# A change to a kernel

A Trainium2 kernel in Tile. Each change is traced through the code before it is run; then its result is given, and at the end why.

## The inputs

From the reference program:

~~~python
D_MODEL = 1024
BATCH = 1
SEQ = 1024
DEPTH = 2
DEC_BATCH = 1
DEC_SEQ = 32
PAST_LEN = 1024
CHUNK = 64
PLE_DIM = 256
N_MIXERS = 2
N_SSD = (DEPTH + 1) // 2
N_MLA = DEPTH // 2
EPS = 1e-6
SSD_D_INNER = 2 * D_MODEL
SSD_HEAD_DIM = 64
SSD_HEADS = SSD_D_INNER // SSD_HEAD_DIM
SSD_GROUPS = 8
SSD_HPG = SSD_HEADS // SSD_GROUPS
SSD_STATE = 128
SSD_CONV_W = 4
SSD_CONV_DIM = SSD_D_INNER + 2 * SSD_GROUPS * SSD_STATE
SSD_IN = SSD_D_INNER + SSD_CONV_DIM + SSD_HEADS
SSD_CHUNK = CHUNK
MLA_HEADS = 16
MLA_NOPE = 64
MLA_ROPE = 32
MLA_V = 64
MLA_Q_LORA = 384
MLA_KV_LORA = 256
MLA_QK = MLA_NOPE + MLA_ROPE
MLA_WIDTH = MLA_HEADS * MLA_V
MLA_IN = MLA_Q_LORA + MLA_KV_LORA + MLA_ROPE + MLA_WIDTH
ROPE_BASE = 10000.0
Q_BLOCK = 128
kernel_name = "hybrid_ssd_mla_streaming_step"
F32 = jnp.float32
~~~

The reference program's inputs, by name, type and shape:

~~~text
x_prompt: float32 [1, 1024, 1024]
x_sample: float32 [1, 32, 1024]
cache_conv: float32 [1, 1, 3, 4096]
state_ssm: float32 [1, 1, 32, 64, 128]
cache_kv_latent: float32 [1, 1, 1024, 256]
cache_k_rope: float32 [1, 1, 1024, 32]
p_prompt: float32 [2, 1, 1024, 256]
p_sample: float32 [2, 1, 32, 256]
ln_w: float32 [2, 1024]
ssd_in_w: float32 [1, 1024, 6176]
ssd_conv_w: float32 [1, 4, 4096]
ssd_conv_b: float32 [1, 4096]
ssd_dt_bias: float32 [1, 32]
ssd_A_log: float32 [1, 32]
ssd_D: float32 [1, 32]
ssd_norm_w: float32 [1, 2048]
ssd_out_w: float32 [1, 2048, 1024]
mla_in_w: float32 [1, 1024, 1696]
mla_q_a_norm: float32 [1, 384]
mla_q_b_w: float32 [1, 384, 1536]
mla_kv_a_norm: float32 [1, 256]
mla_kv_b_w: float32 [1, 256, 2048]
mla_q_nope_norm: float32 [1, 64]
mla_q_rope_norm: float32 [1, 32]
mla_k_nope_norm: float32 [1, 64]
mla_k_rope_norm: float32 [1, 32]
mla_out_w: float32 [1, 1024, 1024]
ple_up_w: float32 [2, 256, 1024]
ple_norm_w: float32 [2, 1024]
ple_gate_w: float32 [2, 1024, 1024]
~~~

## The kernel

This version passes the check below. Parts that the changes do not touch are left out, as marked.

~~~python
import math
from contextlib import ExitStack
import numpy as np
import concourse.bass as bass
import concourse.tile as tile
from concourse import mybir
F32 = mybir.dt.float32
F32R = mybir.dt.float32r
AF = mybir.ActivationFunctionType
ALU = mybir.AluOpType
AX = mybir.AxisListType
EPS = 1e-6
BIG = 2.0 ** 100
P = 128
# ... lines 15 to 18 left out
T = 1056
HB = [(0, 528), (528, 528)]
SCALE = 96.0 ** -0.5
# ... lines 22 to 31 left out
PV, NPV = _pv_layout()
def layout(inp):
    f = lambda a: np.ascontiguousarray(np.asarray(a), dtype=np.float32)
    g = {k: np.asarray(v) for k, v in inp.items()}
    A = {}
# ... lines 37 to 41 left out
    cols = []
# ... lines 43 to 66 left out
    put("qn", np.tile(g["mla_q_nope_norm"][0], 2)[:, None])
    put("kn", np.tile(g["mla_k_nope_norm"][0], 2)[:, None])
    swap = lambda v: np.concatenate([v[16:], v[:16]])
    put("qr", np.tile(g["mla_q_rope_norm"][0], 4)[:, None])
# ... lines 71 to 87 left out
    qh = qb.reshape(3, P, 16, 96)
# ... lines 89 to 103 left out
    bd = np.zeros((3, P, P), np.float32)
    bd[0] = np.kron(np.eye(2), np.ones((64, 64)))
    bd[1] = np.kron(np.eye(4), np.ones((32, 32)))
# ... lines 107 to 112 left out
    A["cosT"] = f(np.tile(cT, (4, 1)))
    A["sinT"] = f(np.tile(sT, (4, 1)))
# ... lines 115 to 141 left out
def rsqrt(nc, c, out, ps, scale, eps):
    nc.scalar.activation(out, ps, AF.Ln, bias=eps, scale=scale)
    nc.scalar.activation(out, out, AF.Exp, scale=-0.5)
def sigmoid(nc, out, x):
    nc.scalar.activation(out, x, AF.Exp, scale=-1.0)
    nc.vector.tensor_scalar(out, out, 1e30, None, op0=ALU.min)
    nc.scalar.activation(out, out, AF.Ln, bias=1.0)
    nc.scalar.activation(out, out, AF.Exp, scale=-1.0)
def load_weight(c, src, nk, m, scale=None):
    nc = c.nc
    raw = c.wp.tile([P, nk, m], F32, tag="wraw", name="wraw")
    nc.sync.dma_start(raw, src)
    if scale is not None:
        ws = c.wp.tile([P, nk, m], F32, tag="wraw", name="wsc")
        nc.gpsimd.tensor_tensor(ws, raw, bc_last(scale, m), op=ALU.mult)
        raw = ws
    wh = c.wp.tile([P, nk, m], F32R, tag="wh", name="wh")
    wl = c.wp.tile([P, nk, m], F32R, tag="wl", name="wl")
    nc.scalar.activation(wh, raw, AF.Copy)
    nc.gpsimd.tensor_tensor(wl, raw, wh.bitcast(F32), op=ALU.subtract)
    return wh, wl
def gemm(c, ps, w, acts, sl, m=P, first=True, last=True):
    wh, wl = w
    n = len(acts)
    for k, (ah, al) in enumerate(acts):
        a, b = ah[:, sl], al[:, sl]
        for i, (ww, aa) in enumerate(((wh, a), (wh, b), (wl, a))):
            c.nc.tensor.matmul(ps, ww[:, k, :m], aa, start=first and k == 0 and i == 0, stop=last and k == n - 1 and i == 2)
# ... lines 170 to 172 left out
    (eng_l or nc.vector).tensor_tensor(l, x, h.bitcast(F32), op=ALU.subtract)
def pvc(c, name, i=0, n=1, rows=P):
    o, _ = PV[name]
    return c.pv[:rows, o + i : o + i + n]
def phase_ssd(c, ctx):
    nc, tc, I, O = c.nc, c.tc, c.I, c.O
    es = ExitStack()
    hnp = es.enter_context(tc.tile_pool(name="hn", bufs=1))
    hn = []
    mm = es.enter_context(tc.tile_pool(name="ps_mm", bufs=3, space=bass.MemoryType.PSUM))
    pt = es.enter_context(tc.tile_pool(name="ps_tr", bufs=2, space=bass.MemoryType.PSUM))
    py = es.enter_context(tc.tile_pool(name="ps_y", bufs=1, space=bass.MemoryType.PSUM))
    pst = es.enter_context(tc.tile_pool(name="ps_st", bufs=1, space=bass.MemoryType.PSUM))
    pn = es.enter_context(tc.tile_pool(name="ps_n", bufs=1, space=bass.MemoryType.PSUM))
    for j in range(3):
        hh, hl = [], []
        for k in range(8):
            hh.append(hnp.tile([P, TILES1[j][1]], F32R, tag=f"hh{j}", name=f"hh{j}_{k}", bufs=8))
            hl.append(hnp.tile([P, TILES1[j][1]], F32R, tag=f"hl{j}", name=f"hl{j}_{k}", bufs=8))
        hn.append((hh, hl))
    with tc.tile_pool(name="xin", bufs=2) as xp:
        for j, (o, n) in enumerate(TILES1):
# ... lines 195 to 197 left out
            sq = xp.tile([P, 8, n], F32, tag="sq", name=f"sq{j}", bufs=1)
# ... lines 199 to 212 left out
    def mblock(wsrc, m, evac):
        w = load_weight(c, wsrc, 8, m)
        for j, (o, n) in enumerate(TILES1):
            ps = mm.tile([P, 512], F32, tag="mm", name="mm")
            acts = list(zip(hn[j][0], hn[j][1]))
# ... lines 218 to 228 left out
    with tc.tile_pool(name="dt", bufs=1) as dp:
# ... lines 230 to 234 left out
        e, w, w2, pp = t("e"), t("w"), t("w2"), t("pp")
        nc.scalar.activation(e, xr, AF.Abs)
        nc.scalar.activation(e, e, AF.Exp, scale=-1.0)
# ... lines 238 to 244 left out
        nc.vector.scalar_tensor_tensor(pp, pp, 1.0, w, op0=ALU.add, op1=ALU.mult)
# ... lines 246 to 248 left out
        nc.vector.scalar_tensor_tensor(dtv, pp, 2.0, xr, op0=ALU.mult, op1=ALU.add)
# ... lines 250 to 282 left out
    wk = es.enter_context(tc.tile_pool(name="work", bufs=1))
# ... lines 284 to 311 left out
    def scan_group(g, S):
# ... lines 313 to 318 left out
        for ch in range(9):
# ... lines 320 to 332 left out
            tr = pt.tile([P, 512], F32, tag="tr", name="tr")
# ... lines 334 to 338 left out
            xd = wk.tile([P, 256], F32, tag="xd", name="xd", bufs=2)
            xe = wk.tile([P, 256], F32, tag="xe", name="xe", bufs=2)
            bt = wk.tile([P, 128], F32, tag="bt", name="bt", bufs=2)
            cbm = wk.tile([P, 128], F32, tag="cbm", name="cbm", bufs=2)
            hs = slice(4 * g, 4 * g + 4)
            nc.vector.tensor_tensor(xd[:L].rearrange("p (h q) -> p h q", q=64), xv, bc_last(tokT[:L, ch, 4 * g : 4 * g + 4], 64), op=ALU.mult)
            nc.vector.tensor_tensor(xe[:L].rearrange("p (h q) -> p h q", q=64), xv, bc_last(tokT[:L, ch, 64 + 4 * g : 64 + 4 * g + 4], 64), op=ALU.mult)
            nc.scalar.activation(bt[:L], tr[:L, 256:384], AF.Copy)
            nc.vector.tensor_tensor(cbm[:L, :L], tr[:L, 384 : 384 + L], c.tri[:L, :L], op=ALU.mult)
            dm = wk.tile([P, 4, 128], F32, tag="dm", name="dm", bufs=2)
            for h in range(4):
                nc.vector.tensor_scalar(dm[:L, h, :L], ab[:L, h, :L], tokT[:L, ch, 32 + 4 * g + h : 33 + 4 * g + h], 0.0, op0=ALU.subtract, op1=ALU.min)
            ex = wk.tile([P, 4, 128], F32, tag="ex", name="ex", bufs=2)
            nc.scalar.activation(ex[:L, :, :L], dm[:L, :, :L], AF.Exp)
            nc.vector.tensor_tensor(ex[:L, :, :L], ex[:L, :, :L], bc_mid(cbm[:L, :L], 4), op=ALU.mult)
            yp = py.tile([P, 2, 2, 128], F32, tag="y", name="yp")
            if hT is not None:
# ... lines 356 to 360 left out
            st = pst.tile([P, 512], F32, tag="st", name="st")
            nc.tensor.matmul(st[:, :256], bt[:L], xe[:L], start=True, stop=True)
            hN = wk.tile([P, 256], F32, tag="hT", name="hT", bufs=3)
            if hT is None:
                nc.vector.tensor_copy(hN, st[:, :256])
            else:
                hm = wk.tile([P, 256], F32, tag="hm", name="hm")
                nc.gpsimd.tensor_tensor(hm.rearrange("p (h q) -> p h q", q=64), hT.rearrange("p (h q) -> p h q", q=64),
                                        bc_last(cd_all[:, hs, ch], 64), op=ALU.mult)
                nc.vector.tensor_tensor(hN, hm, st[:, :256], op=ALU.add)
            yo = ys[j][:, :, oy : oy + L]
            if hT is None:
                nc.vector.tensor_copy(yo, yp[:, :, 0, :L])
            else:
                t1 = wk.tile([P, 2, 128], F32, tag="t1", name="t1")
                nc.vector.tensor_tensor(t1[:, :, :L], yp[:, :, 1, :L], eb[:, :, :L], op=ALU.mult)
                nc.vector.tensor_tensor(yo, yp[:, :, 0, :L], t1[:, :, :L], op=ALU.add)
            hT = hN
            if ch in (2, 5, 8):
                o, n = TILES1[j]
                for b in range(2):
                    yb = ys[j][:, b, :n]
                    nc.vector.scalar_tensor_tensor(yb, S["x"][b][:, o : o + n], pvc(c, "D", 2 * g + b), yb, op0=ALU.mult, op1=ALU.add)
        nc.scalar.dma_start(O["ssm_o"][1][:, 256 * g : 256 * g + 256], hT)
    def finish(g, S, j):
        o, n = TILES1[j]
        y = S["y"][j]
        sq = wk.tile([P, 2, 384], F32, tag="sq", name="ysq")
        nc.scalar.activation(sq[:, :, :n], y[:, :, :n], AF.Square)
        ss = wk.tile([P, 384], F32, tag="yss", name="yss")
        nc.gpsimd.tensor_tensor(ss[:, :n], sq[:, 0, :n], sq[:, 1, :n], op=ALU.add)
        ps = pn.tile([P, 512], F32, tag="n", name="psy")
        nc.tensor.matmul(ps[:, :n], c.ones, ss[:, :n], start=True, stop=True)
        r = wk.tile([P, 384], F32, tag="yr", name="yr")
        rsqrt(nc, c, r[:, :n], ps[:, :n], 1.0 / 256, c.eps)
        for b in range(2):
            yb = y[:, b, :n]
            nc.vector.scalar_tensor_tensor(yb, yb, pvc(c, "snw", 2 * g + b), r[:, :n], op0=ALU.mult, op1=ALU.mult)
# ... lines 399 to 402 left out
    Ss = [{} for _ in range(9)]
# ... lines 404 to 406 left out
    def x_block(g, b):
        Ss[g].setdefault("x", []).append(conv_block(I["inW"][6 * g + 2 + b], 2 * g + b))
# ... lines 409 to 433 left out
    es.close()
# ... lines 435 to 437 left out
    return c.ps.tile([P, 2, 512], F32, tag="mm2", name=name, bufs=3)
def gemm2(c, ps, w, acts, kofs=0, nk=None, m=P, first=True, last=True):
    for a in range(2):
        gemm(c, ps[:m, a, :264], w, acts, slice(264 * a, 264 * a + 264), m, first, last)
def sumsq(c, pool, x, acc, first, wt=None):
    nc = c.nc
    if first:
        nc.scalar.activation(acc, x, AF.Square)
    else:
        sq = wt("sq") if wt else pool.tile([P, 528], F32, tag="sq", name="sq", bufs=2)
        nc.scalar.activation(sq, x, AF.Square)
        nc.gpsimd.tensor_tensor(acc, acc, sq, op=ALU.add)
def norm_r(c, pool, acc, n, tag):
    nc = c.nc
    ps = c.ps.tile([P, 2, 512], F32, tag="n2", name="n2", bufs=1)
# ... lines 453 to 455 left out
    rsqrt(nc, c, pair(r), ps[:, :, :264], 1.0 / n, c.eps)
    return r
def phase_out(c, src_d, W, nkb, res, hpool, tmp, ypool, half_done):
    nc = c.nc
    hs, rs = [], []
    for hf, (o, n) in enumerate(HB):
        acts = []
        for k in range(nkb):
# ... lines 464 to 468 left out
            acts.append((yh, yl))
        row = []
        acc = tmp.tile([P, 528], F32, tag="acc", name="acc", bufs=2)
        for m in range(8):
            ps = mm2(c, "pso")
            for u in range(nkb // 8):
                w = load_weight(c, W[m][:, 8 * u : 8 * u + 8], 8, P)
                gemm2(c, ps, w, acts[8 * u : 8 * u + 8], first=u == 0, last=u == nkb // 8 - 1)
# ... lines 477 to 479 left out
            nc.vector.tensor_tensor(pair(h), ps[:, :, :264], pair(xr), op=ALU.add)
# ... lines 481 to 483 left out
            sumsq(c, tmp, h, acc, m == 0)
            row.append((hh, hl))
        hs.append(row)
        rs.append(norm_r(c, tmp, acc, 1024, "r"))
    return hs, rs
def phase_ple(c, i, hs, rs, tmp, ppool, emit):
    nc, I = c.nc, c.I
    pact = []
    for hf, (o, n) in enumerate(HB):
        row = []
        for k in range(2):
# ... lines 495 to 497 left out
            pl = ppool.tile([P, 528], F32R, tag="pL", name="pL", bufs=4)
            split(c, ph, pl, raw)
            row.append((ph, pl))
        pact.append(row)
    for m in range(8):
        wu = load_weight(c, I[f"upW{i}"][m], 2, P)
        wg = load_weight(c, I[f"gateW{i}"][m], 8, P, scale=pvc(c, f"plen{i}", 0, 8))
        for hf in range(2):
# ... lines 506 to 508 left out
            nc.scalar.activation(pair(u), pu[:, :, :264], AF.Copy)
            pg = mm2(c, "pg")
            gemm2(c, pg, wg, hs[hf])
            t1 = ppool.tile([P, 528], F32, tag="t1", name="t1", bufs=2)
            nc.vector.tensor_tensor(pair(t1), pg[:, :, :264], pair(rs[hf]), op=ALU.mult)
            sigmoid(nc, t1, t1)
            nc.vector.tensor_tensor(u, t1, u, op=ALU.mult)
            hr = ppool.tile([P, 528], F32, tag="hr", name="hr", bufs=1)
            hh, hl = hs[hf][m]
            nc.gpsimd.tensor_tensor(hr, hh.bitcast(F32), hl.bitcast(F32), op=ALU.add)
            nc.vector.tensor_tensor(u, u, hr, op=ALU.add)
            emit(m, hf, u)
def phase_mla_in(c, h1s, r1, tmp, st):
    nc, tc, I, O = c.nc, c.tc, c.I, c.O
    def wt(name):
        return tmp.tile([P, 528], F32, tag="w", name=name, bufs=12)
    def mblock(wsrc, m, evac):
        w = load_weight(c, wsrc, 8, m, scale=pvc(c, "lnw1", 0, 8))
# ... lines 527 to 530 left out
    def latent(nblk, wofs, n, wname, done):
        raws = [[None] * nblk for _ in range(2)]
        accs = [None, None]
        for b in range(nblk):
            def ev(hf, ps, b=b):
                raw = wt("lraw")
                nc.vector.tensor_tensor(pair(raw), ps, pair(r1[hf]), op=ALU.mult)
                if b == 0:
                    accs[hf] = tmp.tile([P, 528], F32, tag="acc", name="acc", bufs=2)
                sumsq(c, tmp, raw, accs[hf], b == 0, wt)
                raws[hf][b] = raw
            mblock(I["miW"][wofs + b], P, ev)
        for hf in range(2):
            r = norm_r(c, tmp, accs[hf], n, "rl")
            for b in range(nblk):
                raw = raws[hf][b]
                nc.vector.scalar_tensor_tensor(raw, raw, pvc(c, wname, b), r, op0=ALU.mult, op1=ALU.mult)
                done(b, hf, raw)
    def split_to(pairs, cols, x, xs):
        h, l = pairs
        hv, lv = h[:, cols], l[:, cols]
        nc.scalar.activation(hv, x[:, xs], AF.Copy)
        nc.vector.tensor_tensor(lv, x[:, xs], hv.bitcast(F32), op=ALU.subtract)
    def kv_done(b, hf, x):
# ... lines 555 to 557 left out
        split_to(st.latp[b], slice(o, o + n), x, slice(0, n))
        if hf == 1:
            split_to(st.lats[b], slice(1024, 1056), x, slice(496, 528))
            nc.gpsimd.tensor_copy(st.latn[:, b], x[:, 496:528])
    latent(2, 0, 256, "kvan", kv_done)
    def ev_kr(hf, ps):
        cs = slice(528 * hf, 528 * hf + 528)
        kraw, kswp, ksq, krr = (wt(n)[:32] for n in ("kraw", "kswp", "ksq", "krr"))
        cosk, sink = wt("cosk")[:32], wt("sink")[:32]
        nc.sync.dma_start(cosk, I["cosT"][:32, cs])
        nc.sync.dma_start(sink, I["sinT"][:32, cs])
        nc.vector.tensor_tensor(pair(kraw), ps, pair(r1[hf][:32]), op=ALU.mult)
        nc.scalar.activation(ksq, kraw, AF.Square)
        pn = c.ps.tile([P, 2, 512], F32, tag="n2", name="n2", bufs=1)
        for a in range(2):
            nc.tensor.matmul(pn[:32, a, :264], c.bd32[:32, :32], ksq[:, 264 * a : 264 * a + 264], start=True, stop=True)
        rsqrt(nc, c, pair(krr), pn[:32, :, :264], 1.0 / 32, c.eps[:32])
        nc.sync.dma_start(kswp[0:16], kraw[16:32])
        nc.sync.dma_start(kswp[16:32], kraw[0:16])
        nc.vector.scalar_tensor_tensor(cosk, kraw, pvc(c, "krn", rows=32), cosk, op0=ALU.mult, op1=ALU.mult)
        nc.vector.scalar_tensor_tensor(sink, kswp, pvc(c, "krs", rows=32), sink, op0=ALU.mult, op1=ALU.mult)
        nc.vector.tensor_tensor(cosk, cosk, sink, op=ALU.add)
        nc.vector.tensor_tensor(cosk, cosk, krr, op=ALU.mult)
        nc.sync.dma_start(O["kr_o"][:, cs], cosk)
        nc.sync.dma_start(c.kr_d[0][:, cs], cosk)
    mblock(I["krW"], 32, ev_kr)
    latent(3, 2, 384, "qan", lambda b, hf, x: split_to(st.qan[b], slice(528 * hf, 528 * hf + 528), x, slice(0, 528)))
    for b in range(8):
        def ev(hf, ps, b=b):
            gh = wt("gh")
            nc.vector.tensor_tensor(pair(gh), ps, pair(r1[hf]), op=ALU.mult)
            th = wt("gt")
            sigmoid(nc, th, gh)
# ... lines 591 to 652 stand in the diff
    todo = [(p, a) for p in range(8) for a in range(3)]
    def unit():
        if todo:
# ... lines 656 to 662 stand in the diff
        nc.sync.dma_start(krn[32 * q : 32 * q + 32, 1024:1056], c.kr_d[0][:, 1024:1056])
    latt = sp.tile([P, 9, 256], F32, name="latt")
    nc.sync.dma_start(latt[:, 0:8], I["latt"])
    unit()
# ... lines 667 to 673 stand in the diff
        w = load_weight(c, I["qbN"][v], 3, 256)
        ps = bank("psq")
        for k in range(3):
            ah, al = st.qan[k]
            for i, (a, w_) in enumerate(((ah, w[0]), (al, w[0]), (ah, w[1]))):
# ... lines 679 to 685 stand in the diff
    nc.vector.tensor_reduce(rr[:, 1], sq[:, :, 64:96], axis=AX.X, op=ALU.add)
    rsqrt(nc, c, rr[:, 0], rr[:, 0], 1.0 / 64, c.eps[:32])
    rsqrt(nc, c, rr[:, 1], rr[:, 1], 1.0 / 32, c.eps[:32])
    wq = sp.tile([32, 96], F32, name="wq")
    nc.sync.dma_start(wq, I["wq32"])
    cs = sp.tile([32, 64], F32, name="cs")
    nc.sync.dma_start(cs, I["cs32"])
    nc.vector.tensor_tensor(qs[:, :, 64:96], qs[:, :, 64:96], bc_last(rr[:, 1], 32), op=ALU.mult)
    nc.vector.tensor_tensor(qs[:, :, 64:96], qs[:, :, 64:96], bc_mid(wq[:, 64:96], 16), op=ALU.mult)
    t = sp.tile([32, 16, 32], F32, name="qt")
# ... lines 696 to 705 stand in the diff
    unit()
    qrt = sp.tile([96, 512], F32R, name="qrt")
    pq = bank("pq")
    for h in range(16):
        nc.tensor.transpose(pq[:96, 32 * h : 32 * h + 32], q3[:, h].rearrange("p a d -> p (a d)"), c.ident[:32, :32])
    nc.scalar.activation(qrt, pq[:96], AF.Copy)
    nc.vector.tensor_tensor(qrt[32:64], pq[32:64], qrt[32:64].bitcast(F32), op=ALU.subtract)
    qnt = [[sp.tile([P, 4, 64 * b + 64], F32R, name=f"qnt{b}{i}") for i in range(2)] for b in range(2)]
    for b in range(2):
        for q_ in qnt[b]:
            nc.gpsimd.memset(q_.bitcast(F32), 0.0)
    pq2 = bank("pq2")
    for p in range(8):
        nc.tensor.transpose(pq2[:, 32 * p : 32 * p + 32], qn[:, 2 * p : 2 * p + 2].rearrange("p a d -> p (a d)"), c.ident[:32, :32])
    pqv = pq2[:, :256].rearrange("p (a q) -> p a q", q=32)
    for par in range(2):
        r = parts(par)
        for b in range(2):
            col = slice(64 * b + 32 * par, 64 * b + 32 * par + 32)
            dst = qnt[b][0][r, :, col]
            nc.scalar.activation(dst, pqv[r, b::2], AF.Copy)
            nc.vector.tensor_tensor(qnt[b][1][r, :, col], pqv[r, b::2], dst.bitcast(F32), op=ALU.subtract)
    pl_ = bank("plat")
    for b in range(2):
# ... lines 730 to 756 stand in the diff
        for b in range(2):
            nc.sync.dma_start(sg[:, b], c.sg_d[2 * g + b][:, 1024:1056])
        for q0, nt in ((0, 4), (4, 4), (8, 1)):
            L = 128 if nt == 4 else 32
            ptp = bank("ptp").rearrange("p (a n) -> p a n", a=4)
            for t in range(nt):
                nc.tensor.transpose(ptp[:L, t], ppf[:, 128 * (q0 + t) : 128 * (q0 + t) + L], c.ident)
            if q0 == 4:
                nc.vector.tensor_copy(pt[:L, q0 : q0 + nt], ptp[:L, :nt])
            else:
                nc.scalar.activation(pt[:L, q0 : q0 + nt], ptp[:L, :nt], AF.Copy)
        yield
        po = bank("po")
# ... lines 770 to 782 stand in the diff
        for b in range(2):
            for k in range(2):
                nc.tensor.matmul(pz[:, 64 * b : 64 * b + 64], wv[:, k, 128 * b : 128 * b + 128],
                                 ut[:, 128 * k + 64 * b : 128 * k + 64 * b + 64], start=k == 0, stop=k == 1)
        os_ = sp.tile([P, 2, 32], F32, tag="os", name="os", bufs=2)
        pzv = pz[:, :128].rearrange("p (b q) -> p b q", b=2)
        for par in range(2):
            r = parts(par)
            nc.vector.tensor_tensor(os_[r], pzv[r, :, 32 * par : 32 * par + 32], sg[r], op=ALU.mult)
        for b in range(2):
            nc.sync.dma_start(c.o_d[2 * g + b][:, 1024:1056], os_[:, b])
    for g in range(4):
        pp, mx = scores(g)
# ... lines 796 to 801 stand in the diff
    es.close()
ST_PIECES = [
    (0, 0, 512), (0, 512, 512), (1, 128, 384), (1, 512, 512), (2, 256, 256), (2, 512, 512),
# ... lines 805 to 812 stand in the diff
    krt = ap_.tile([P, 1024], F32, tag="op", name="krt")
# ... lines 814 to 820 stand in the diff
        for par in range(2):
            gp, rw = gap_rows(par, i), rope_rows(par, i)
            nc.gpsimd.dma_start(qk["qh"][par][gp], I["qka"][0])
            nc.gpsimd.dma_start(qk["kh"][par][gp], I["qka"][1])
            nc.gpsimd.memset(qk["ql"][par][gp].bitcast(F32), 0.0)
            nc.gpsimd.memset(qk["kl"][par][gp].bitcast(F32), 0.0)
# ... lines 827 to 875 stand in the diff
        for t in range(8):
            ps = c.ps.tile([P, 512], F32, tag="mm", name="psv", bufs=2)
            ts_ = slice(128 * t, 128 * t + 128)
            for k in range(2):
                ah, al = st.latp[k]
                for i, (a, w) in enumerate(((ah, wv[0]), (al, wv[0]), (ah, wv[1]))):
                    nc.tensor.matmul(ps[:, :256], a[:, ts_], w[:, k], start=k == 0 and i == 0, stop=k == 1 and i == 2)
            pv_ = ps[:, :256].rearrange("p (a b d) -> p a b d", a=2, b=2)
            if t in V32:
                vf = ap_.tile([P, 2, 3, 64], F32, tag="vf", name="vf", bufs=len(V32))
                nc.gpsimd.memset(vf[:, :, 1], 1.0)
                nc.scalar.activation(vf[:, :, 0::2], pv_, AF.Copy)
                out.append((vf,))
                continue
            vh = ap_.tile([P, 2, 3, 64], F32R, tag="vh", name="vh", bufs=8 - len(V32))
            vl = ap_.tile([P, 2, 3, 64], F32R, tag="vl", name="vl", bufs=8 - len(V32))
            nc.gpsimd.memset(vh[:, :, 1].bitcast(F32), 1.0)
            nc.gpsimd.memset(vl[:, :, 1].bitcast(F32), 0.0)
            vd = vh[:, :, 0::2]
            nc.scalar.activation(vd, pv_, AF.Copy)
            nc.vector.tensor_tensor(vl[:, :, 0::2], pv_, vd.bitcast(F32), op=ALU.subtract)
            out.append((vh, vl))
        return out
    def row_max(i, par):
        qk = bufs[i]
        qh, ql, kh, kl = (qk[n][par] for n in ("qh", "ql", "kh", "kl"))
        mrow = gap_rows(par, i).start + 10
        mx = ap_.tile([P, 16], F32, tag="mx", name="mx", bufs=2)
        for b in range(8):
            n = max(256, 128 * (b + 1))
            ng, w = (1, n) if n <= 512 else (2, n // 2)
            for a in range(ng):
                ps = c.ps.tile([P, 512], F32, tag="s1", name="s1", bufs=2)
                nc.tensor.matmul(ps[:, :w], qh[:, 128 * b : 128 * b + 128], kh[:, a * w : a * w + w], start=True, stop=True)
                col = b if b < 4 else 2 * b + a
                nc.vector.tensor_reduce(mx[:, col : col + 1], ps[:, : (w if b else 128)], axis=AX.X, op=ALU.max)
        nc.vector.tensor_reduce(mx[:, 4:8], mx[:, 8:16].rearrange("p (a b) -> p a b", b=2), axis=AX.X, op=ALU.max)
        pm = c.ps.tile([P, 512], F32, tag="mm", name="pm", bufs=2)
        nc.tensor.transpose(pm[:8, :128], mx[:, 0:8], c.ident)
        mr = ap_.tile([8, 128], F32R, tag="mr", name="mr", bufs=2)
        nc.scalar.activation(mr, pm[:8, :128], AF.Copy, scale=-1.0)
        nc.gpsimd.dma_start(ql[mrow : mrow + 1, :], mr)
# ... lines 918 to 924 stand in the diff
            q = slice(q0, q0 + n)
            for t, (a_, b_) in enumerate(((kh, qh), (kh, ql), (kl, qh))):
                nc.tensor.matmul(ps[:, :n], a_[:, ks], b_[:, q], start=t == 0, stop=t == 2)
# ... lines 928 to 938 stand in the diff
            l1 = vs[0][:, 64 * par : 64 * par + 128]
            if j in V32:
                nc.tensor.matmul(ob, l1, pf[:, lo:n], start=first, stop=last, skip_group_check=True)
                continue
            if idx in H_ACT:
                nc.scalar.activation(ph[:, :n], pf[:, :n], AF.Copy)
            else:
                nc.vector.tensor_copy(ph[:, :n], pf[:, :n])
            nc.vector.tensor_tensor(pl[:, :n], pf[:, :n], ph[:, :n].bitcast(F32), op=ALU.subtract)
            l2, m2 = (vs[1][:, 0:64], 64) if par == 0 else (vs[1][:, 64:192], 128)
            nc.tensor.matmul(ob, l1, ph[:, :n], start=first, stop=False, skip_group_check=True)
            nc.tensor.matmul(ob, l1, pl[:, :n], start=False, stop=False, skip_group_check=True)
            nc.tensor.matmul(ob[:m2], l2, ph[:, :n], start=False, stop=last, skip_group_check=True)
# ... lines 952 to 982 stand in the diff
        nc.sync.dma_start(c.o_d[p][:, :1024], opair)
    es.close()
def build(tc, nc, I, O, dbg=None, ngroups=8, upto=9):
    c = Ctx()
    c.tc, c.nc, c.I, c.O, c.ngroups = tc, nc, I, O, ngroups
    dbg = dbg or {}
    ctx = ExitStack()
    with ctx:
        cp = ctx.enter_context(tc.tile_pool(name="const", bufs=1))
        c.wp = ctx.enter_context(tc.tile_pool(name="wts", bufs=2))
        c.dp = ctx.enter_context(tc.tile_pool(name="dscr", bufs=1, space=bass.MemoryType.DRAM))
        def scratch(name, shape):
            return [c.dp.tile(shape[1:], F32, name=f"{name}{i}") for i in range(shape[0])]
        c.y_d = scratch("y_d", [16, P, T])
        c.h1_d = scratch("h1_d", [8, P, T])
        c.sg_d = scratch("sg_d", [8, P, T])
        c.o_d = scratch("o_d", [8, P, T])
        c.kr_d = scratch("kr_d", [1, 32, T])
# ... lines 1001 to 1005 left out
        bd = cp.tile([P, 2, P], F32, name="bd")
        nc.sync.dma_start(bd, I["bd"])
        c.bd64, c.bd32 = bd[:, 0], bd[:, 1]
        c.eps = cp.tile([P, 1], F32, name="eps")
        nc.vector.memset(c.eps, EPS)
# ... lines 1011 to 1015 left out
        def stop():
            for e in reversed(opened):
                e.close()
        def pool(name, side="left", **kw):
            e = ExitStack()
            opened.append(e)
            return e.enter_context(tc.tile_pool(name=name, bufs=1, side=side, reuse_waits="tile", **kw)), e
        c.ps, ps_es = pool("psA", space=bass.MemoryType.PSUM)
        hp, hp_es = pool("hp", "right")
        tmp, tmp_es = pool("tmpA")
        yp, yp_es = pool("yp")
        c.ybufs = 16
        hs, rs = phase_out(c, c.y_d, I["outW"], 16, I["xres"], hp, tmp, yp, None)
        yp_es.close()
        h1p, h1_es = pool("h1p")
        pp, pp_es = pool("pp")
        h1s = [[None] * 8 for _ in range(2)]
        accs = [None, None]
        def emit0(m, hf, h1):
# ... lines 1035 to 1039 left out
            if m == 0:
                accs[hf] = tmp.tile([P, 528], F32, tag="acc", name="acc1", bufs=2)
            sumsq(c, tmp, h1, accs[hf], m == 0)
        phase_ple(c, 0, hs, rs, tmp, pp, emit0)
        if upto < 3:
            return stop()
        pp_es.close()
        hp_es.close()
        mp, mp_es = pool("mp", "right")
        st = Ctx()
        st.qan = [(mp.tile([P, T], F32R, name=f"qanH{k}"), mp.tile([P, T], F32R, name=f"qanL{k}")) for k in range(3)]
        st.latp = [(mp.tile([P, 1024], F32R, name=f"lpH{k}"), mp.tile([P, 1024], F32R, name=f"lpL{k}")) for k in range(2)]
        sp_, sp_es = pool("lats", "right")
        st.lats = [(sp_.tile([P, T], F32R, name=f"lsH{k}"), sp_.tile([P, T], F32R, name=f"lsL{k}")) for k in range(2)]
        st.latn = sp_.tile([P, 2, 32], F32, name="latn")
        mt, mt_es = pool("mt", "right")
        r1 = [norm_r(c, mt, accs[hf], 1024, "r1") for hf in range(2)]
        for k in range(2):
            for a in range(2):
                raw = mt.tile([P, 528], F32, tag="w", name="lc", bufs=12)[:, :512]
                nc.sync.dma_start(raw, I["latc"][:, k, 512 * a : 512 * a + 512])
                cols = slice(512 * a, 512 * a + 512)
                split(c, st.lats[k][0][:, cols], st.lats[k][1][:, cols], raw)
        phase_mla_in(c, h1s, r1, mt, st)
        mt_es.close()
        h1_es.close()
# ... lines 1066 to 1078 stand in the diff
            return stop()
        c.ps, ps_es = pool("psD", space=bass.MemoryType.PSUM)
        hp, hp_es = pool("hp2", "right")
        tmp, tmp_es = pool("tmpD")
        yp, yp_es = pool("op")
        c.ybufs = 16
        hs, rs = phase_out(c, c.o_d, I["oW"], 8, c.h1_d, hp, tmp, yp, None)
        yp_es.close()
        pp, pp_es = pool("pp2")
        phase_ple(c, 1, hs, rs, tmp, pp, lambda m, hf, h1: nc.sync.dma_start(
            O["y_o"][m, :, 528 * hf : 528 * hf + 528], h1))
        pp_es.close()
        tmp_es.close()
        hp_es.close()
        ps_es.close()
def kernel(**inputs):
# ... lines 1095 to 1098 left out
    I = {k[3:]: nc.dram_tensor(k, v.shape, mybir.dt.from_np(v.dtype), kind="ExternalInput").ap() for k, v in arrays.items()}
# ... lines 1100 to 1104 left out
    y = r["y_o"].reshape(1024, T).T
    lat = r["lat_o"].reshape(256, T).T
    kr = r["kr_o"].T
# ... lines 1108 to 1114 left out
~~~

## The check

Each version is built for the chip and then run in the instruction-level simulator with its race detector on. The run must end, and the outputs must be finite and agree with the reference within bounds. A version can fail by a data race, a semaphore race, a deadlock, NaN or inf, wrong values, a read of memory that it has not written, or a refusal by the build. The simulator fills memory that was never written with NaN and refuses most reads of bytes that still belong to an earlier tile. Tile gives a tile its slot at its first write; tiles of one tag take their slots in the order in which the code first writes them, while other ready work may be reordered; a deadlock over slots is found when the kernel is built.

## Change 1, to the kernel above

~~~diff
--- before.py
+++ after.py
@@ -591,62 +591,52 @@
             nc.vector.tensor_tensor(gh, th, gh, op=ALU.mult)
             nc.sync.dma_start(c.sg_d[b][:, 528 * hf : 528 * hf + 528], gh)
         mblock(I["miW"][5 + b], P, ev)
-def head_norm(c, tmp, ps, w, n, bd, eps):
+def head_sq(c, ps, n):
+    sq = c.pre.tile([P, 512], F32, tag="hsq", name="hsq", bufs=2)
+    c.nc.scalar.activation(sq[:, :n], ps, AF.Square)
+    return sq
+def head_norm(c, ps, sq, w, n, bd, tag="mm"):
     nc = c.nc
-    sq = tmp.tile([P, 512], F32, tag="hsq", name="hsq", bufs=2)
-    nc.scalar.activation(sq[:, :n], ps, AF.Square)
-    pn = c.ps.tile([P, 512], F32, tag="mm", name="hn", bufs=2)
+    pn = c.ps.tile([P, 512], F32, tag=tag, name="hn", bufs=2)
     nc.tensor.matmul(pn[:, :n], bd[0], sq[:, :n], start=True, stop=True)
-    r = tmp.tile([P, 512], F32, tag="hr_", name="hr_", bufs=2)
-    rsqrt(nc, c, r[:, :n], pn[:, :n], 1.0 / bd[1], eps)
-    if w is None:
-        return r
-    x = tmp.tile([P, 512], F32, tag="hx", name="hx", bufs=2)
+    r = c.pre.tile([P, 512], F32, tag="hr_", name="hr_", bufs=2)
+    rsqrt(nc, c, r[:, :n], pn[:, :n], 1.0 / bd[1], c.eps)
+    x = c.pre.tile([P, 512], F32, tag="hx", name="hx", bufs=4)
     nc.vector.scalar_tensor_tensor(x[:, :n], ps, w, r[:, :n], op0=ALU.mult, op1=ALU.mult)
     return x
 def parts(par):
     return slice(64 * par, 64 * par + 64)
-def split_heads(c, bufs_h, bufs_l, x, cols, n, eng_l):
-    nc = c.nc
-    for par in range(2):
-        p = parts(par)
-        hv = bufs_h[par][p, cols]
-        nc.scalar.activation(hv, x[p, :n], AF.Copy)
-        eng_l.tensor_tensor(bufs_l[par][p, cols], x[p, :n], hv.bitcast(F32), op=ALU.subtract)
 def rope_rows(par, i=0):
     o = 32 * i + (64 if par == 0 else 0)
     return slice(o, o + 32)
 def gap_rows(par, i=0):
     return rope_rows(par, 1 - i)
-def phase_sample(c, st):
+KEYB = 4
+def phase_sample(c, st, tail):
     nc, tc, I, O = c.nc, c.tc, c.I, c.O
     es = ExitStack()
     sp = es.enter_context(tc.tile_pool(name="smp", bufs=1, reuse_waits="tile"))
     NA = 352
+    turn = [0]
     def bank(name):
-        return c.ps.tile([P, 512], F32, tag="mm", name=name, bufs=5)
+        turn[0] ^= 1
+        return c.ps.tile([P, 512], F32, tag=("mm", "s1")[turn[0]], name=name, bufs=2)
     units, kt = [], {}
     def key_gemm(p, a):
         if a == 0:
             kt[p] = (
-                sp.tile([P, T], F32R, tag="kh", name=f"skh{p}", bufs=4),
-                sp.tile([P, T], F32R, tag="kl", name=f"skl{p}", bufs=4),
+                sp.tile([P, T], F32R, tag="kh", name=f"skh{p}", bufs=KEYB),
+                sp.tile([P, T], F32R, tag="kl", name=f"skl{p}", bufs=KEYB),
                 load_weight(c, I["kW"][p], 2, P),
             )
         ps = bank("psk")
         gemm(c, ps[:, :NA], kt[p][2], st.lats, slice(NA * a, NA * a + NA))
-        sq = sp.tile([P, NA], F32, tag="hsq", name="hsq", bufs=3)
-        nc.scalar.activation(sq, ps[:, :NA], AF.Square)
-        units.append((p, a, ps, sq))
+        units.append((p, a, ps, head_sq(c, ps[:, :NA], NA)))
     def key_norm():
         p, a, ps, sq = units.pop(0)
         cols = slice(NA * a, NA * a + NA)
-        pn = bank("hn")
-        nc.tensor.matmul(pn[:, :NA], c.bd64, sq, start=True, stop=True)
-        r = sp.tile([P, NA], F32, tag="hr_", name="hr_", bufs=2)
-        rsqrt(nc, c, r, pn[:, :NA], 1.0 / 64, c.eps)
-        x = sp.tile([P, NA], F32, tag="hx", name="hx", bufs=2)
-        nc.vector.scalar_tensor_tensor(x, ps[:, :NA], pvc(c, "kn"), r, op0=ALU.mult, op1=ALU.mult)
+        turn[0] ^= 1
+        x = head_norm(c, ps[:, :NA], sq, pvc(c, "kn"), NA, (c.bd64, 64), ("mm", "s1")[turn[0]])[:, :NA]
         h, l = kt[p][0], kt[p][1]
         nc.scalar.activation(h[:, cols], x, AF.Copy)
         nc.vector.tensor_tensor(l[:, cols], x, h[:, cols].bitcast(F32), op=ALU.subtract)
@@ -656,7 +646,7 @@
             key_gemm(*todo.pop(0))
         if len(units) > 1 or (units and not todo):
             key_norm()
-    krn = sp.tile([96, T], F32, name="krs_")
+    krn = sp.tile([96, T], F32, tag="t3", name="krs_")
     krs = sp.tile([96, T], F32R, name="krst")
     for q in range(3):
         nc.sync.dma_start(krn[32 * q : 32 * q + 32, 0:1024], I["krc"])
@@ -667,7 +657,7 @@
     unit()
     nc.scalar.activation(krs, krn, AF.Copy)
     nc.vector.tensor_tensor(krs[64:96], krn[64:96], krs[64:96].bitcast(F32), op=ALU.subtract)
-    qs = sp.tile([32, 16, 96], F32, name="qs")
+    qs = sp.tile([32, 16, 96], F32, tag="t1", name="qs")
     qsf = qs.rearrange("p h d -> p (h d)")
     sl = slice(1024, 1056)
     for v in range(6):
@@ -679,7 +669,7 @@
                 nc.tensor.matmul(ps[:32, :256], a[:, sl], w_[:, k], start=k == 0 and i == 0, stop=k == 2 and i == 2)
         nc.scalar.activation(qsf[:, 256 * v : 256 * v + 256], ps[:32, :256], AF.Copy)
         unit()
-    sq = sp.tile([32, 16, 96], F32, tag="q3", name="sqq")
+    sq = sp.tile([32, 16, 96], F32, tag="t2", name="sqq")
     nc.scalar.activation(sq, qs, AF.Square)
     rr = sp.tile([32, 2, 16], F32, name="rr")
     nc.vector.tensor_reduce(rr[:, 0], sq[:, :, 0:64], axis=AX.X, op=ALU.add)
@@ -696,10 +686,10 @@
     nc.vector.tensor_tensor(t[:, :, 0:16], qs[:, :, 80:96], bc_mid(cs[:, 32:48], 16), op=ALU.mult)
     nc.vector.tensor_tensor(t[:, :, 16:32], qs[:, :, 64:80], bc_mid(cs[:, 48:64], 16), op=ALU.mult)
     nc.vector.tensor_tensor(qs[:, :, 64:96], qs[:, :, 64:96], bc_mid(cs[:, 0:32], 16), op=ALU.mult)
-    q3 = sp.tile([32, 16, 3, 32], F32, tag="q3", name="q3")
+    q3 = sp.tile([32, 16, 3, 32], F32, tag="t2", name="q3")
     for i in range(3):
         nc.vector.tensor_tensor(q3[:, :, i], qs[:, :, 64:96], t, op=ALU.add)
-    qn = sp.tile([32, 16, 64], F32, name="qn")
+    qn = sp.tile([32, 16, 64], F32, tag="t3", name="qn")
     nc.vector.tensor_tensor(qn, qs[:, :, 0:64], bc_last(rr[:, 0], 64), op=ALU.mult)
     nc.vector.tensor_tensor(qn, qn, bc_mid(wq[:, 0:64], 16), op=ALU.mult)
     unit()
@@ -730,27 +720,29 @@
         nc.tensor.transpose(pl_[:32, 128 * b : 128 * b + 128], st.latn[:, b], c.ident)
     nc.vector.tensor_copy(latt[:32, 8], pl_[:32, :256])
     def scores(g):
-        pss = c.ps.tile([P, 3, 512], F32, tag="s3", name="pss", bufs=1)
+        pss = [c.ps.tile([P, 512], F32, tag=t, name="pss", bufs=2)[:, :NA] for t in ("o", "o", "st")]
+        mx = sp.tile([P, 12], F32, tag="mx", name="mx", bufs=2)
+        pp = sp.tile([P, 3, NA], F32, tag="t2", name="pp")
         for a in range(3):
             cols = slice(NA * a, NA * a + NA)
-            nc.tensor.matmul(pss[:, a, :NA], qrt[:, 128 * g : 128 * g + 128], krs[:, cols], start=True, stop=False, skip_group_check=True)
+            nc.tensor.matmul(pss[a], qrt[:, 128 * g : 128 * g + 128], krs[:, cols], start=True, stop=False, skip_group_check=True)
             for b in range(2):
                 p = 2 * g + b
                 kh, kl = kt[p][0], kt[p][1]
                 for i, (a_, b_) in enumerate(((0, kh), (1, kh), (0, kl))):
-                    nc.tensor.matmul(pss[: 64 * b + 64, a, :NA], qnt[b][a_][:, g], b_[:, cols], start=False,
+                    nc.tensor.matmul(pss[a][: 64 * b + 64], qnt[b][a_][:, g], b_[:, cols], start=False,
                                      stop=b == 1 and i == 2, skip_group_check=True)
-        sv = pss[:, :, :NA]
-        pp = sp.tile([P, 3, NA], F32, tag="pp", name="pp", bufs=1)
-        mx = sp.tile([P, 4], F32, tag="mx", name="mx", bufs=2)
-        nc.vector.tensor_reduce(mx[:, 0:1], sv, axis=AX.XY, op=ALU.max)
-        nc.vector.tensor_scalar(mx[:, 1:2], mx[:, 0:1], -SCALE, None, op0=ALU.mult)
-        nc.scalar.activation(pp, sv, AF.Exp, bias=mx[:, 1:2], scale=SCALE, accum_out=mx[:, 2:3])
-        nc.vector.reciprocal(mx[:, 3:4], mx[:, 2:3])
-        return pp, mx
+            nc.vector.tensor_reduce(mx[:, a : a + 1], pss[a], axis=AX.X, op=ALU.max)
+        nc.vector.tensor_reduce(mx[:, 3:4], mx[:, 0:3], axis=AX.X, op=ALU.max)
+        nc.vector.tensor_scalar(mx[:, 3:4], mx[:, 3:4], -SCALE, None, op0=ALU.mult)
+        for a in range(3):
+            nc.scalar.activation(pp[:, a], pss[a], AF.Exp, bias=mx[:, 3:4], scale=SCALE, accum_out=mx[:, 4 + a : 5 + a])
+        nc.vector.tensor_reduce(mx[:, 7:8], mx[:, 4:7], axis=AX.X, op=ALU.add)
+        nc.vector.reciprocal(mx[:, 8:9], mx[:, 7:8])
+        return pp, mx[:, 8:9]
     def output(g, pp, mx):
         ppf = pp.rearrange("p a n -> p (a n)")
-        pt = sp.tile([P, 9, 128], F32, tag="pt", name="pt", bufs=2)
+        pt = sp.tile([P, 9, 128], F32, tag="t1", name="pt")
         wv = sp.tile([P, 2, 256], F32, tag="wv", name="wv", bufs=2)
         nc.sync.dma_start(wv, I["vW"][g])
         sg = sp.tile([P, 2, 32], F32, tag="sgs", name="sgs", bufs=2)
@@ -770,13 +762,13 @@
         for t in range(9):
             L = 128 if t < 8 else 32
             nc.tensor.matmul(po[:, :256], pt[:L, t], latt[:L, t], start=t == 0, stop=t == 8)
-        un = sp.tile([P, 256], F32, tag="un", name="un", bufs=2)
-        nc.vector.tensor_scalar(un, po[:, :256], mx[:, 3:4], None, op0=ALU.mult)
+        un = sp.tile([P, 256], F32, tag="un", name="un")
+        nc.vector.tensor_scalar(un, po[:, :256], mx, None, op0=ALU.mult)
         yield
         pu = bank("pu")
         for b in range(2):
             nc.tensor.transpose(pu[:, 128 * b : 128 * b + 128], un[:, 128 * b : 128 * b + 128], c.ident)
-        ut = sp.tile([P, 256], F32, tag="ut", name="ut", bufs=2)
+        ut = sp.tile([P, 256], F32, tag="ut", name="ut")
         nc.scalar.activation(ut, pu[:, :256], AF.Copy)
         yield
         pz = bank("pz")
@@ -796,6 +788,8 @@
         out = output(g, pp, mx)
         for _ in range(2):
             unit()
+        if g == 3:
+            tail()
         for _ in out:
             unit()
         unit()
@@ -805,8 +799,43 @@
     (3, 256, 256), (3, 512, 512), (4, 512, 512), (5, 640, 384), (6, 768, 256), (7, 768, 256),
 ]
 H_ACT = (1, 4, 7, 10)
+L_ENG = ("vector", "gpsimd")
 V32 = (0, 3, 7)
-def phase_prompt(c, st):
+class Prompt:
+    def __init__(self, c, st):
+        self.c, self.st, self.x = c, st, {}
+    def rope_block(self, g):
+        c, nc, I = self.c, self.c.nc, self.c.I
+        w = load_weight(c, I["qrW"][g], 3, P)
+        fq = c.pre.tile([P, 1024], F32, tag="ropf", name="ropf")
+        sw = c.pre.tile([P, 1024], F32, tag="rops", name="rops")
+        for a in range(2):
+            cols = slice(512 * a, 512 * a + 512)
+            ps = c.ps.tile([P, 512], F32, tag="mm", name="psr", bufs=2)
+            gemm(c, ps, w, self.st.qan, cols)
+            x = head_norm(c, ps, head_sq(c, ps, 512), pvc(c, "qr"), 512, (c.bd32, 32))
+            for h in range(4):
+                lo, hi = slice(32 * h, 32 * h + 16), slice(32 * h + 16, 32 * h + 32)
+                nc.sync.dma_start(sw[lo, cols], x[hi])
+                nc.sync.dma_start(sw[hi, cols], x[lo])
+            wc = c.pre.tile([P, 512], F32, tag="wcos", name="wcos")
+            ws = c.pre.tile([P, 512], F32, tag="wsin", name="wsin")
+            nc.sync.dma_start(wc, I["cosT"][:, cols])
+            nc.sync.dma_start(ws, I["sinT"][:, cols])
+            nc.vector.tensor_tensor(fq[:, cols], x, wc, op=ALU.mult)
+            nc.vector.tensor_tensor(sw[:, cols], sw[:, cols], ws, op=ALU.mult)
+            nc.vector.tensor_tensor(fq[:, cols], fq[:, cols], sw[:, cols], op=ALU.add)
+        self.rope = fq
+    def prep(self, p):
+        c, I = self.c, self.c.I
+        self.x[p] = out = []
+        for wsrc, nk, acts, wn in ((I["qnW"][p], 3, self.st.qan, "qn"), (I["kW"][p], 2, self.st.latp, "kn")):
+            w = load_weight(c, wsrc, nk, P)
+            for a in range(2):
+                ps = c.ps.tile([P, 512], F32, tag="mm", name="psqk", bufs=2)
+                gemm(c, ps, w, acts, slice(512 * a, 512 * a + 512))
+                out.append(head_norm(c, ps, head_sq(c, ps, 512), pvc(c, wn), 512, (c.bd64, 64)))
+def phase_prompt(c, st, pr):
     nc, tc, I, O = c.nc, c.tc, c.I, c.O
     es = ExitStack()
     ap_ = es.enter_context(tc.tile_pool(name="att", bufs=1, reuse_waits="tile"))
@@ -814,7 +843,7 @@
     for q in range(4):
         nc.sync.dma_start(krt[32 * q : 32 * q + 32], c.kr_d[0][:, :1024])
     bufs = []
-    for i in range(2):
+    def operands(i):
         qk = {}
         for nm in ("qh", "ql", "kh", "kl"):
             qk[nm] = [ap_.tile([P, 1024], F32R, name=f"{nm}{i}{par}") for par in range(2)]
@@ -827,49 +856,22 @@
             nc.scalar.activation(qk["kh"][par][rw], krt[rw], AF.Copy)
             nc.vector.tensor_tensor(qk["kl"][par][rw], krt[rw], qk["kh"][par][rw].bitcast(F32), op=ALU.subtract)
         bufs.append(qk)
-    def rope_block(g):
-        w = load_weight(c, I["qrW"][g], 3, P)
-        fq = ap_.tile([P, 1024], F32, tag="ropf", name="ropf")
-        sw = ap_.tile([P, 1024], F32, tag="rops", name="rops")
-        for a in range(2):
-            cols = slice(512 * a, 512 * a + 512)
-            ps = c.ps.tile([P, 512], F32, tag="mm", name="psr", bufs=2)
-            gemm(c, ps, w, st.qan, cols)
-            r = head_norm(c, st.tmp, ps, None, 512, (c.bd32, 32), c.eps)
-            nc.vector.scalar_tensor_tensor(fq[:, cols], ps, pvc(c, "qr"), r, op0=ALU.mult, op1=ALU.mult)
-        for h in range(4):
-            nc.sync.dma_start(sw[32 * h : 32 * h + 16], fq[32 * h + 16 : 32 * h + 32])
-            nc.sync.dma_start(sw[32 * h + 16 : 32 * h + 32], fq[32 * h : 32 * h + 16])
-        for a in range(2):
-            cols = slice(512 * a, 512 * a + 512)
-            wc = ap_.tile([P, 512], F32, tag="wcos", name="wcos")
-            ws = ap_.tile([P, 512], F32, tag="wsin", name="wsin")
-            nc.sync.dma_start(wc, I["cosT"][:, cols])
-            nc.sync.dma_start(ws, I["sinT"][:, cols])
-            nc.vector.tensor_tensor(fq[:, cols], fq[:, cols], wc, op=ALU.mult)
-            nc.vector.tensor_tensor(sw[:, cols], sw[:, cols], ws, op=ALU.mult)
-            nc.vector.tensor_tensor(fq[:, cols], fq[:, cols], sw[:, cols], op=ALU.add)
-        return fq
-    def qk_pair(g, i, rope):
+    def fill(p):
+        i, x = p % 2, pr.x.pop(p)
         qk = bufs[i]
-        w = load_weight(c, I["qnW"][2 * g + i], 3, P)
-        for a in range(2):
-            cols = slice(512 * a, 512 * a + 512)
-            ps = c.ps.tile([P, 512], F32, tag="mm", name="psq", bufs=2)
-            gemm(c, ps, w, st.qan, cols)
-            x = head_norm(c, st.tmp, ps, pvc(c, "qn"), 512, (c.bd64, 64), c.eps)
-            split_heads(c, qk["qh"], qk["ql"], x, cols, 512, nc.gpsimd)
         for par in range(2):
-            rw = rope_rows(par, i)
-            nc.scalar.activation(qk["qh"][par][rw], rope[rw], AF.Copy)
-            nc.vector.tensor_tensor(qk["ql"][par][rw], rope[rw], qk["qh"][par][rw].bitcast(F32), op=ALU.subtract)
-        wk = load_weight(c, I["kW"][2 * g + i], 2, P)
-        for a in range(2):
-            cols = slice(512 * a, 512 * a + 512)
-            ps = c.ps.tile([P, 512], F32, tag="mm", name="psk", bufs=2)
-            gemm(c, ps, wk, st.latp, cols)
-            x = head_norm(c, st.tmp, ps, pvc(c, "kn"), 512, (c.bd64, 64), c.eps)
-            split_heads(c, qk["kh"], qk["kl"], x, cols, 512, nc.gpsimd)
+            r, rw = parts(par), rope_rows(par, i)
+            eng = L_ENG[par]
+            eng = getattr(nc, eng)
+            for a in range(4):
+                dst = qk[("qh", "kh")[a // 2]][par][r, 512 * (a % 2) : 512 * (a % 2) + 512]
+                nc.scalar.activation(dst, x[a][r], AF.Copy)
+            nc.scalar.activation(qk["qh"][par][rw], pr.rope[rw], AF.Copy)
+            for a in range(4):
+                cols = slice(512 * (a % 2), 512 * (a % 2) + 512)
+                h, l = qk[("qh", "kh")[a // 2]][par][r, cols], qk[("ql", "kl")[a // 2]][par][r, cols]
+                eng.tensor_tensor(l, x[a][r], h.bitcast(F32), op=ALU.subtract)
+            nc.vector.tensor_tensor(qk["ql"][par][rw], pr.rope[rw], qk["qh"][par][rw].bitcast(F32), op=ALU.subtract)
     def values(g):
         out = []
         wv = load_weight(c, I["vW"][g], 2, 256)
@@ -918,7 +920,7 @@
     def head(vt, i, par, opair):
         qk = bufs[i]
         qh, ql, kh, kl = (qk[n][par] for n in ("qh", "ql", "kh", "kl"))
-        po = c.ps.tile([P, 2, 512], F32, tag="o", name="o", bufs=1)
+        po = [c.ps.tile([P, 512], F32, tag="o", name="o", bufs=2) for _ in range(2)]
         for idx, (j, q0, n) in enumerate(ST_PIECES):
             ps = c.ps.tile([P, 512], F32, tag="st", name="st", bufs=2)
             ks = slice(128 * j, 128 * j + 128)
@@ -928,11 +930,11 @@
             pf = ap_.tile([P, 512], F32, tag="pf", name="pf", bufs=3)
             if j not in V32:
                 ph = ap_.tile([P, 512], F32R, tag="ph", name="ph", bufs=3)
-                pl = ap_.tile([P, 512], F32R, tag="pl", name="pl", bufs=3)
+                pl = ap_.tile([P, 512], F32R, tag="pl", name="pl", bufs=2)
             lo = max(q0, 128 * j) - q0 if j in V32 else 0
             nc.scalar.activation(pf[:, lo:n], ps[:, lo:n], AF.Exp, scale=SCALE)
             bank = q0 // 512
-            ob = po[:, bank, q0 + lo - 512 * bank : q0 - 512 * bank + n]
+            ob = po[bank][:, q0 + lo - 512 * bank : q0 - 512 * bank + n]
             first = j == 0
             last = (bank == 0 and j == 3) or (bank == 1 and j == 7)
             vs = [v[:, i].rearrange("p a d -> p (a d)") for v in vt[j]]
@@ -952,31 +954,34 @@
         p, sp_ = parts(par), parts(1 - par)
         for a in range(2):
             rec = ap_.tile([P, 512], F32, tag="rec", name="rec")
-            nc.scalar.activation(rec[p], po[sp_, a], AF.Ln)
+            nc.scalar.activation(rec[p], po[a][sp_], AF.Ln)
             nc.scalar.activation(rec[p], rec[p], AF.Exp, scale=-1.0)
-            nc.vector.tensor_tensor(opair[p, 512 * a : 512 * a + 512], po[p, a], rec[p], op=ALU.mult)
-    rope = rope_block(0)
-    qk_pair(0, 0, rope)
+            nc.vector.tensor_tensor(opair[p, 512 * a : 512 * a + 512], po[a][p], rec[p], op=ALU.mult)
+    operands(0)
+    fill(0)
+    row_max(0, 0)
+    operands(1)
     vt = values(0)
-    row_max(0, 0)
+    row_max(0, 1)
+    pr.prep(1)
     for p in range(8):
         g, i = p // 2, p % 2
-        vn = vt
         if p < 7:
-            if i == 1:
-                rope = rope_block(g + 1)
-            qk_pair((p + 1) // 2, 1 - i, rope)
+            fill(p + 1)
+            row_max(1 - i, 0)
+        if p < 6:
+            pr.prep(p + 2)
+            if i == 0:
+                pr.rope_block(g + 1)
         opair = ap_.tile([P, 1024], F32, tag="op", name="op")
         sg = ap_.tile([P, 1024], F32, tag="sg", name="sg")
         nc.sync.dma_start(sg, c.sg_d[p][:, :1024])
-        row_max(i, 1)
         head(vt, i, 0, opair)
         if p < 7:
-            row_max(1 - i, 0)
-        if p < 7 and i == 1:
-            vn = values(g + 1)
+            row_max(1 - i, 1)
         head(vt, i, 1, opair)
-        vt = vn
+        if i == 1 and p < 7:
+            vt = values(g + 1)
         for a in range(2):
             cols = slice(512 * a, 512 * a + 512)
             nc.gpsimd.tensor_tensor(opair[:, cols], opair[:, cols], sg[:, cols], op=ALU.mult)
@@ -1066,13 +1071,15 @@
         tmp_es.close()
         ps_es.close()
         c.ps, ps_es = pool("psB", space=bass.MemoryType.PSUM)
-        st.tmp, t_es = pool("tmpB")
-        phase_sample(c, st)
+        c.pre, pre_es = pool("pre")
+        pr = Prompt(c, st)
+        def tail():
+            pr.prep(0)
+            pr.rope_block(0)
+        phase_sample(c, st, tail)
         sp_es.close()
-        ps_es.close()
-        c.ps, ps_es = pool("psC", space=bass.MemoryType.PSUM)
-        phase_prompt(c, st)
-        t_es.close()
+        phase_prompt(c, st, pr)
+        pre_es.close()
         mp_es.close()
         ps_es.close()
         if upto < 4:
~~~

### Trace

1. The hunks, in order.
   - `head_norm` is split into `head_sq` and `head_norm`. Both use `c.pre`: tags hsq (2 bufs), hr_ (2), hx (4). The norm's PSUM tag becomes a parameter, default "mm".
   - `split_heads` is removed.
   - In `phase_sample`, `bank` alternates "mm" and "s1", 2 bufs each. The key unit uses the shared norm helpers.
   - krn and qn share tag t3, qs and pt share t1, and sqq, q3 and pp share t2.
   - `scores` takes three one-bank tiles ("o", "o", "st") and builds max and sum in pieces in a 12-column mx.
   - un and ut drop to 1 buf.
   - `tail()` is called at g == 3, before the `output` generator starts.
   - New class `Prompt` holds `rope_block` and `prep`. `phase_prompt` gets `operands` and `fill`, po becomes a list, pl goes to 2 bufs, and the main loop is reordered.
   - `build` uses one PSUM pool psB for both phases, opens pool "pre", and closes "lats" between the phases.

2. PSUM total. The tags mm, s1, o and st have 2 one-bank tiles each, which is 8 banks of 8. This closes.

3. Can the alternating banks run out during key units? `unit` leaves one psk pending. A call takes a new psk in one tag and hn in the other.
   - If the old psk is in the new psk's tag, that tag holds two tiles and the other holds hn.
   - If it is in hn's tag, that tag holds old plus hn.
   - psq, pq, pq2 and pl_ are each evacuated before the next `unit()`. Two slots per tag are enough.
   - hsq holds the old and the new sq, which is 2. This closes.

4. Are key tiles ready and freed in time? `unit` runs 2 times before the v loop, 6 in it and 2 after it: 10 gemms and 9 norms.
   - `scores(0)` needs 6 norms. Each g adds 2 + 3 yields + 1 = 6 calls.
   - `scores(1)` needs 12 of 15, and `scores(2)` needs 18 of 21. All 24 are done during g = 2.
   - p = 4 first writes kh at norm 13, after `scores(0)` has read p = 0. KEYB = 4 holds.
   - No unit is pending at `tail()`.

5. Shared tags in smp. krn is last read into krs before qn is written. qs is last read for qn before pt. sqq is reduced before q3, and q3 is transposed before pp. pp(g+1) follows the transposes of pp(g). None of these is a cycle.

6. Values in `scores`. Columns 0..2 hold piece maxima, 3 the total max and then `-SCALE` times it, 4..6 the accumulated sums, 7 their sum, 8 the reciprocal. Every column read has been written. The returned `mx[:, 8:9]` feeds `un`. This is equivalent to the earlier softmax.

7. SBUF during the prompt phase, in bytes per partition.
   - pre: 4096 + 4096 + 8192 + 4096 + 4096 + 2048 + 2048 = 28672.
   - att: op 4096, sixteen operand tiles 65536, values 13 x 1536 = 19968, mx 128, mr 1024, pf 6144, ph 6144, pl 4096, rec 2048, sg 4096: 113280.
   - wts: 6 x 4096 = 24576. mp: 25344 + 16384 = 41728.
   - The sum is 208256. The Trainium skill's SBUF page gives about 208 KiB usable, which leaves about 4,500 for the constants.
   - bd takes 1024, and ident, ones and tri about 1536. The width of pv is in a left-out line. It appears to fit, without certainty.

8. Does hx hold enough tiles in `tail()`? `pr.prep(0)` loops over two weights and two halves, each appending a `head_norm` result: 4 hx tiles kept in `self.x[0]`. They fill `bufs=4`. `pr.rope_block(0)` then does `x = head_norm(...)` for a = 0, a fifth hx tile. The first four are read only in `fill(0)`. In code order the fifth cannot be written. Other ready work may be reordered, so the question is whether fill(0)'s reads of x[0] can run first.

9. What x[0] waits for. Its last reader is the subtraction for par = 1. It needs `qk["qh"]` and `qk["ql"]` of both parities, but not the rope data: the rope rows are separate partitions. The operand tiles are in att, opened after smp closes and standing on the same left side. With `reuse_waits="tile"` each waits for the smp tiles under it.

10. Which smp tiles lie there? The first `tile()` calls in smp are krn (4224), krst (4224) and latt (9 x 256 x 4 = 9216). kh and kl are requested only inside the first `unit()`. In that order latt occupies 8448..17664. In order of first write, with krst later, it occupies 4224..13440. In att, krt takes 0..4096, qh00 4096..8192, qh01 8192..12288, ql00 12288..16384. With att laid out in request order, qh01 overlaps latt under both orders of smp, so fill(0)'s par = 1 write must wait for latt's last reader.

11. Latt's last reader is `nc.tensor.matmul(po[:, :256], pt[:L, t], latt[:L, t], ...)` in `output(3)`. The generator body runs in `for _ in out`, after `tail()`. It first takes three `ptp` banks through `bank`, whose tag alternates, so at least one is "mm", and pt needs all three.

12. Can that mm bank be written while the fifth hx tile is blocked? In `rope_block(0)`, a = 0: psr in mm slot A, hn in slot B. hn is freed after the rsqrt. The `scalar_tensor_tensor` that reads psr cannot write x, so A stays held. For a = 1: psr takes B, and hn needs a third mm slot while A and B are both held. The ptp tile of tag mm is behind this hn in the tag's order, so it cannot be written.

13. The cycle: x of rope a = 0 waits for an hx slot, so for fill(0) to finish x[0]. That waits for qh01's bytes, so for latt and po(3). Those wait for ptp in mm, behind rope's second hn, which waits for the first psr, held until x is written. Nothing in the ring can be hoisted. The address step rests on slots being laid out in request or first-write order.

14. The same shortage in the main loop: `pr.prep(p + 2)` holds four, then `pr.rope_block(g + 1)` asks for more. There fill(p+2)'s reads of x wait only for head(p), which uses the o and st tags, and values and row maxima of p were made earlier. Reordering can resolve that case, so the tail is the decisive one.

15. Remaining places. `fill` splits on VectorE and GpSimd from SBUF only, so no PSUM operand reaches GpSimd. po as a list keeps the same bank and column arithmetic. rope(g+1) is made at even p up to 4, before fill(2g+2) reads it. vt is replaced only after both heads of the odd pair. `rope_block` swaps x before the cosine product, and the qr weight is applied in `head_norm`, as fq had it. No value fault appears.

16. Weighing: values, PSUM total and legality hold, and space is narrow but seems to fit. The fault met first is the slot cycle at `tail()`, five hx tiles against four with the mm tag blocked in front of `output(3)`. The forecast is that the build finds a deadlock. The remaining doubt is pool placement.

Verdict before the run: it deadlocks (chance of passing: 27 in 100).

### Result

The version deadlocked.

~~~text
DeadlockException: Deadlock detected!
Tile wcos_15158 (needed by I-15160, InstDMACopy from kernel.py::823) is waiting for a slot of tag 'wcos' (without tag= or offset=, a tile's tag is its name) of pool 'pre' (bufs=1); all of that tag's slots are held by wcos_15124.
Tile wsin_15159 (needed by I-15161, InstDMACopy from kernel.py::824) is waiting for a slot of tag 'wsin' (without tag= or offset=, a tile's tag is its name) of pool 'pre' (bufs=1); all of that tag's slots are held by wsin_15125.
Tile hx_15114 (needed by I-15115, InstTensorScalarPtr from kernel.py::605) is waiting for a slot of tag 'hx' (without tag= or offset=, a tile's tag is its name) of pool 'pre' (bufs=4); all of that tag's slots are held by hx_15030, hx_15049, hx_15071, hx_15087.
Tile wh_15516 (needed by I-15518, InstActivation from kernel.py::160) is waiting for a slot of tag 'wh' (without tag= or offset=, a tile's tag is its name) of pool 'wts' (bufs=2); all of that tag's slots are held by wh_15328, wh_15472.
Tile hn_15143 (needed by I-15144, InstMatmult from kernel.py::601) is waiting for a slot of tag 'mm' of pool 'psB' (bufs=2); all of that tag's slots are held by psr_15097, psr_15131.
Tile wraw_15659 (needed by I-15660, InstDMACopy from kernel.py::153) is waiting for a slot of tag 'wraw' (without tag= or offset=, a tile's tag is its name) of pool 'wts' (bufs=2); all of that tag's slots are held by wraw_15514, wraw_15615.
If the tiles on a line above must be live at the same time, raise bufs= for their tag or give some of them another tag.
  line 1108, in kernel: with tile.TileContext(nc, schedule_with_timeline_sim=True) as tc:
~~~

## Trying a fix

Steps 8, 12 and 13 found it: `hx_15114` is rope's fifth tile behind the four of `prep(0)`, and `hn_15143` waits behind `psr_15097` and `psr_15131`. Rope's short-lived tiles must precede the retained four; step 14's place gets the same order, while a fifth buffer costs 2048 bytes.

~~~diff
--- before.py
+++ after.py
@@ -971,7 +971,7 @@
             row_max(1 - i, 0)
         if p < 6:
-            pr.prep(p + 2)
             if i == 0:
                 pr.rope_block(g + 1)
+            pr.prep(p + 2)
         opair = ap_.tile([P, 1024], F32, tag="op", name="op")
         sg = ap_.tile([P, 1024], F32, tag="sg", name="sg")
@@ -1075,6 +1075,6 @@
         pr = Prompt(c, st)
         def tail():
+            pr.rope_block(0)
             pr.prep(0)
-            pr.rope_block(0)
         phase_sample(c, st, tail)
         sp_es.close()
~~~

Both rope tiles are released by their copies and cosine products before `prep` takes four hx slots, which exactly suffice until `fill`. `fill(p + 1)` still reads the old rope before ropf is rewritten. No buffer or value changes. The remaining risk is a hidden fault, above all the narrow SBUF total with an unprinted pv width, or a race in the joined phases; a pass is more likely than not. Chance of passing: 77 in 100.

The patched version passed the check.

The run confirms that rope's two `hx` tiles before the four kept ones remove the deadlock for the check; the patched version was not run on a chip. It cures the fault and gives up only the order of `prep` before `rope_block`. No run tested the main-loop swap alone, so its need is not proven. A separate tag for rope's x would be another place, if its 2048 bytes fit.

## Why change 1 failed

The rule is the stated one: tiles of one tag are first written in code order, and a slot is taken only when it is free. Kept results that fill a tag therefore hold back the next tile of that tag until their reader has run. This is a deadlock only where that reader itself waits for work that stands behind the blocked tile; otherwise the reader can be ordered first. Before the change, `split_heads` consumed each x at once, and the rope block ran after the sample phase, so its `mm` tiles could not stand in front of `output(3)`.

The link from `fill(0)` back to `output(3)`, through operand tiles lying over `smp` bytes, is likely; the message does not name it.

On a chip. The build stops while the instructions are being ordered, so no program exists and nothing reaches a chip.

On a chip. The build stops while the instructions are being ordered, so no program exists and nothing reaches a chip.

The trace in hindsight. The forecast was right. Steps 8 and 12 decided it and hold. The recounts hold: 10 gemms and 9 norms before `scores(0)`, 28672, 113280 and 208256 bytes, and the latt and `qh01` overlap with att laid out in request order. Steps 9 and 10 rested on an assumed pool placement, which the message does not show, so that link stays likely. Step 7 left the constants open because the width of pv is in a left-out line; the patched version keeps the same pools and tile sizes, so that space fits. Step 14's main-loop shortage is absent from the patched version, which swaps the calls there too; whether reordering would have resolved it was not run.

To carry over. When results are kept in a list for a later consumer, count them against the tag's `bufs`, then look for any other caller of the same helper placed before that consumer. Check which PSUM slots that caller holds while blocked, and whether the consumer's predecessors need them.
